# A change to a kernel

A Trainium2 kernel in Tile. Each change is traced through the code before it is run; then its result is given, and at the end why.

## The inputs

From the reference program:

~~~python
D_MODEL = 1024
BATCH = 1
SEQ = 512
DEPTH = 2
GRID_W = 64
HEAD_DIM = 64
NA_HEADS = (D_MODEL // 2) // HEAD_DIM
GQA_Q_HEADS = (D_MODEL // 2) // HEAD_DIM
GQA_KV_HEADS = GQA_Q_HEADS // 4
NA_KH_MAX = 8
NA_KW = 16
ROPE_THETA = 10000.0
Q_BLOCK = 128
NA_WIDTH = NA_HEADS * HEAD_DIM
GQA_WIDTH = GQA_Q_HEADS * HEAD_DIM
KV_WIDTH = GQA_KV_HEADS * HEAD_DIM
MIX_WIDTH = NA_WIDTH + GQA_WIDTH
IN_SPLITS = [NA_WIDTH, NA_WIDTH, NA_WIDTH, GQA_WIDTH, KV_WIDTH, KV_WIDTH]
IN_WIDTH = sum(IN_SPLITS)
IN_SPLIT_POINTS = [int(p) for p in np.cumsum(IN_SPLITS)[:-1]]
MEM_LEN = 256
MEM_HEADS = 4
MEM_HEAD_DIM = 128
MEM_WIDTH = MEM_HEADS * MEM_HEAD_DIM
D_FF = ((8 * D_MODEL // 3 + 127) // 128) * 128
CONV_W = 3
EPS = 1e-6
NEG_INF = -1e30
kernel_name = "hybrid_na_gqa_memxattn_convffn_encoder"
_drawn_inputs = setup_inputs
def setup_inputs(seed: int = 0) -> dict:
    key = jax.random.key(seed)
    ks = jax.random.split(key, 24)
    f32 = jnp.float32
    def normal(k, shape, scale):
        return jax.random.normal(k, shape, f32) * scale
    def gain(k, shape):
        return 1.0 + 0.02 * jax.random.normal(k, shape, f32)
    L = DEPTH
    return {
        "x": normal(ks[0], (BATCH, SEQ, D_MODEL), 1.0),
        "mem": normal(ks[1], (BATCH, MEM_LEN, D_MODEL), 1.0),
        "norm_mix": gain(ks[2], (L, D_MODEL)),
        "w_in": normal(ks[3], (L, D_MODEL, IN_WIDTH), D_MODEL ** -0.5),
        "na_rpb": normal(ks[4], (L, NA_HEADS, 2 * NA_KH_MAX - 1, 2 * NA_KW - 1), 0.1),
        "gqa_q_norm": gain(ks[5], (L, HEAD_DIM)),
        "gqa_k_norm": gain(ks[6], (L, HEAD_DIM)),
        "w_out": normal(ks[7], (L, MIX_WIDTH, D_MODEL), MIX_WIDTH ** -0.5),
        "norm_mem_q": gain(ks[8], (L, D_MODEL)),
        "norm_mem_kv": gain(ks[9], (L, D_MODEL)),
        "w_mem_q": normal(ks[10], (L, D_MODEL, MEM_WIDTH), D_MODEL ** -0.5),
        "w_mem_kv": normal(ks[11], (L, D_MODEL, 2 * MEM_WIDTH), D_MODEL ** -0.5),
        "w_mem_o": normal(ks[12], (L, MEM_WIDTH, D_MODEL), MEM_WIDTH ** -0.5),
        "norm_ffn": gain(ks[13], (L, D_MODEL)),
        "w_up": normal(ks[14], (L, D_MODEL, 2 * D_FF), D_MODEL ** -0.5),
        "conv_w": normal(ks[15], (L, CONV_W, 2 * D_FF), CONV_W ** -0.5),
        "conv_b": normal(ks[16], (L, 2 * D_FF), 0.02),
        "w_down": normal(ks[17], (L, D_FF, D_MODEL), D_FF ** -0.5),
        "norm_final": gain(ks[18], (D_MODEL,)),
    }
def setup_inputs(seed=0):
    import zlib
    import numpy as np
    out = dict(_drawn_inputs(seed))
    spreads = {}
    factors = {'norm_mix': 8.0,
     'na_rpb': 3.788,
     'gqa_q_norm': 8.0,
     'gqa_k_norm': 8.0,
     'norm_mem_q': 8.0,
     'norm_mem_kv': 8.0,
     'conv_b': 2.692,
     'norm_final': 2.91}
    for name, (base, spread) in spreads.items():
        noise = np.random.default_rng([zlib.crc32(name.encode()), seed]).standard_normal(out[name].shape)
        drawn = base * np.exp(spread * noise) if base else spread * noise
        out[name] = __import__('jax').numpy.asarray(drawn.astype(out[name].dtype))
    for name, factor in factors.items():
        out[name] = (out[name] * factor).astype(out[name].dtype)
    return out
~~~

## The kernel

This version passes the check below. Parts that the changes do not touch are left out, as marked.

~~~python
from contextlib import ExitStack
import numpy as np
import concourse.bass as bass
import concourse.tile as tile
from concourse import mybir
from concourse.masks import make_identity
from concourse._compat import with_exitstack
F32 = mybir.dt.float32
F32R = mybir.dt.float32r
AF = mybir.ActivationFunctionType
ALU = mybir.AluOpType
AX = mybir.AxisListType
PSUM = bass.MemoryType.PSUM
DRAM = bass.MemoryType.DRAM
P = 128
S = 512
D = 1024
DEPTH = 2
GW = 64
ROWS = 8
NB = S // P
KC = D // P
HD = 64
MEMN = 256
MB = MEMN // P
D_FF = 2816
NF = D_FF // P
GROUPS = [(0, 8), (8, 7), (15, 7)]
EPS = 1e-6
BIG = 3.0e38
MASKED = -1.0e30
WIN = [0, 64, 192, 256]
WTYPE = [0, 1, 1, 2]
NA_ORDER = [("q", 0), ("k", 0), ("q", 1), ("k", 1), ("v", 0), ("q", 2), ("k", 2), ("v", 1), ("q", 3), ("k", 3)]
G_MIX, G_MQ, G_MKV, G_FFN, CW, CB = 0, 8, 16, 24, 32, 32 + 6 * NF
NPAR = CB + 2 * NF
GQA_ORDER = ["k", 0, 1, "v", 2, 3]
NA_FILL = 2650
GQA_FILL = [3050] * 16 + [4500, 4500, 4500, 6000]
MEM_FILL = [1, 1, 1, 2, 1, 0, 0, 2, 0, 1, 2]
MEM_STEPS = [1, 0, 1, 1, 1, 1, 1, 1, 1] + [0] * 11
N_RAW, N_W, AHEAD, AHEAD_HELD, N_WARM, N_LATE, N_FIRST = 2, 4, 2, 5, 10, 4, 3
class InOrder:
    def __init__(self, tc, engine):
        self.tc, self.engine = tc, engine
    def __getattr__(self, name):
        op = getattr(self.engine, name)
        return lambda *a, **k: self.tc.keep_in_program_order(op(*a, **k))
class Counted(InOrder):
    ns = 0.0
    def matmul(self, out, lhsT, rhs, **k):
        n = 1
        for d in rhs.shape[1:]:
            n *= d
        self.ns += max(107.0, (n + 32) / 2.4)
        return self.tc.keep_in_program_order(self.engine.matmul(out, lhsT, rhs, **k))
class Free:
    def __init__(self, engine):
        self.engine = engine
    def __getattr__(self, name):
        return getattr(self.engine, name)
class PartsView:
    def __init__(self, parts, first):
        self.parts, self.first = parts, first
    def __getitem__(self, i):
        return self.parts[self.first + i]
class Late:
    def __init__(self):
        self.todo, self.ticking = [], False
    def __call__(self, n, fn):
        self.todo.append([n if self.ticking else n + 1, fn])
    def tick(self):
        for e in self.todo:
            e[0] -= 1
        now = [e for e in self.todo if e[0] <= 0]
        self.todo = [e for e in self.todo if e[0] > 0]
        self.ticking = True
        for _, fn in now:
            fn()
        self.ticking = False
    def flush(self):
        while self.todo:
            self.tick()
class Filler:
    def __init__(self, pe, late, *gens):
        self.pe, self.late, self.gens, self.owed, self.gate = pe, late, list(gens), 0.0, None
    def closed(self):
        return not self.gens or self.gate is not None and not self.gate()
    def step(self, n):
        while n > 0 and not self.closed():
            try:
                self.gate = next(self.gens[0])
                n -= 1
            except StopIteration:
                self.gens.pop(0)
            self.late.tick()
    def run(self, ns):
        self.owed += ns
        while self.owed > 0 and not self.closed():
            t = self.pe.ns
            self.step(1)
            self.owed -= self.pe.ns - t
    def finish(self):
        self.step(1 << 30)
        assert not self.gens
        self.late.flush()
def weave(n, steps, filler, quanta):
    last = max(st[0] for st in steps if st)
    for s in range(n + last):
        pieces = iter(quanta(s))
        for st in steps:
            if st is None:
                filler(next(pieces))
            elif 0 <= s - st[0] < n:
                st[1](s - st[0])
@with_exitstack
def encoder_kernel(ctx: ExitStack, tc: tile.TileContext, t: dict, out: bass.AP):
    nc = tc.nc
    PE, SP = Counted(tc, nc.tensor), InOrder(tc, nc.sync)
    late = Late()
    ACT_IN_ORDER = InOrder(tc, nc.scalar)
    ACT, DVE, POOL = Free(nc.scalar), Free(nc.vector), Free(nc.gpsimd)
    cpool = ctx.enter_context(tc.tile_pool(name="cpool", bufs=1))
    xpool = ctx.enter_context(tc.tile_pool(name="xpool", bufs=1))
    wpool = ctx.enter_context(tc.tile_pool(name="wpool", bufs=N_W))
    rpool = ctx.enter_context(tc.tile_pool(name="rpool", bufs=22))
    tpool = ctx.enter_context(tc.tile_pool(name="tpool", bufs=10))
    spool = ctx.enter_context(tc.tile_pool(name="spool", bufs=24))
    psum = ctx.enter_context(tc.tile_pool(name="psum", bufs=2, space=PSUM))
    uid = [0]
    def nm(s):
        uid[0] += 1
        return f"{s}_{uid[0]}"
    def rtile(shape, dt=F32R):
        return rpool.tile([P, *shape], dt, tag="r", name=nm("r"), padded_shape=[P, *pad(shape)])
    def pad(shape):
        n = 1
        for s in shape[1:]:
            n *= s
        return [1024 // n, *shape[1:]]
    def rpair():
        hl = rtile((2, S))
        return hl[:, 0, :], hl[:, 1, :]
    def tmp(shape=(S,)):
        return tpool.tile([P, *shape], F32, tag="t", name=nm("t"))
    def small(n):
        return spool.tile([P, n], F32, tag="s", name=nm("s"), padded_shape=[P, 16])
    def ps(tag, bufs):
        return psum.tile([P, S], F32, tag=tag, name=nm(tag), bufs=bufs)
    ps_mm = lambda: ps("mm", 4)
# ... lines 151 to 153 left out
    plan, raws, ready = [], [], []
    done = [0]
    def emit_raw():
        key, loads, nk, ncol, eng = plan[len(raws)]
        if eng[1:] == "x":
            raw = rtile((nk, ncol), F32)
        else:
            raw = wpool.tile([P, nk, ncol], F32, tag="raw", name=nm("raw"), bufs=N_RAW)
        for dst, src in loads:
            SP.dma_start(dst(raw), src)
        raws.append(raw)
    def emit_split(act=ACT, cuts=2):
# ... lines 166 to 173 left out
        else:
            hi = wpool.tile([P, nk, ncol], F32R, tag="hi", name=nm("hi"))
            lo = wpool.tile([P, nk, ncol], F32R, tag="lo", name=nm("lo"))
        for i in range(cuts):
            k = slice(nk * i // cuts, nk * (i + 1) // cuts)
            act.copy(hi[:, k], raw[:, k])
            (POOL if eng[0] == "P" else DVE).tensor_sub(lo[:, k], raw[:, k], f(hi)[:, k])
        ready.append((hi, lo))
    def get_w(key):
        n = done[0]
        assert plan[n][0] == key, (plan[n][0], key)
        ahead = n + 1 + AHEAD
        while ahead < min(len(plan), n + 1 + AHEAD_HELD) and plan[ahead][4][1:] == "r":
            ahead += 1
        while len(ready) < min(len(plan), ahead):
            while len(raws) < min(len(plan), len(ready) + N_RAW):
                emit_raw()
            emit_split()
        while len(raws) < min(len(plan), len(ready) + N_RAW):
            emit_raw()
        done[0] += 1
        w = ready[n]
        ready[n] = None
        return w
    def cols(key, w, k0, nk, c0, ncol, eng="P"):
        src = w[k0 * P : (k0 + nk) * P, c0 : c0 + ncol].rearrange("(k p) c -> p k c", p=P)
        if plan:
            loads = [(lambda r: r, src)]
        else:
            h = nk // 2
            loads = [(lambda r: r[:, :h], src[:, :h]), (lambda r: r[:, h:], src[:, h:])]
        plan.append((key, loads, nk, ncol, eng))
    def plan_up(l, j):
        cols(("up", j, 0), t["w_up"][l], 0, KC, P * j, P)
        cols(("up", j, 1), t["w_up"][l], 0, KC, D_FF + P * j, P)
    def plan_down(l, g):
        for m in range(KC):
            held = l + 1 == DEPTH and g + 1 == len(GROUPS) and m >= 2
            cols(("down", g, m), t["w_down"][l], *GROUPS[g], P * m, P, "Pr" if held else "P")
    def plan_memv(l, g):
        for kh in range(2):
            cols(("memv", g, kh), t["w_mem_kv"][l], 4 * kh, 4, 512 + 256 * g, 256)
    def plan_layer(l):
        w_in, w_out = t["w_in"][l], t["w_out"][l]
        for n, p in NA_ORDER:
            if n == "v":
                for kh in range(2):
                    cols((n, p, kh), w_in, 4 * kh, 4, 1024 + 256 * p, 256, "DP"[kh])
            else:
                eng = {("q", 0): "D", ("k", 0): "D", ("q", 1): "Dx"}.get((n, p), "P") if l == 0 else "P"
                cols((n, p), w_in, 0, KC, (0 if n == "q" else 512) + P * p, P, eng)
        for n, g in enumerate(GQA_ORDER):
            c = {"k": 2048, "v": 2176}.get(g)
            cols(("g", g), w_in, 0, KC, 1536 + P * g if c is None else c, P)
        for mp in range(4):
            cols(("outn", mp), w_out, 0, 4, 256 * mp, 256, "P")
        for m in range(4):
            cols(("memk", m), t["w_mem_kv"][l], 0, KC, P * m, P)
        for g in range(2):
            plan_memv(l, g)
        for mp in range(4):
            c = slice(256 * mp, 256 * mp + 256)
            plan.append((("outg", 0, mp), [
                (lambda r: r[0:64], w_out[512:768, c].rearrange("(k p) c -> p k c", p=64)),
                (lambda r: r[64:128], w_out[768:1024, c].rearrange("(k p) c -> p k c", p=64)),
            ], 4, 256, "P"))
        for h in range(4):
            cols(("memq", h), t["w_mem_q"][l], 0, KC, P * h, P)
        for mp in range(4):
            cols(("memo", 0, mp), t["w_mem_o"][l], 0, 4, 256 * mp, 256)
        for g, (j0, nj) in enumerate(GROUPS):
            for j in range(j0 + (g > 0), j0 + nj):
                plan_up(l, j)
            if g + 1 < len(GROUPS):
                plan_up(l, j0 + nj)
            plan_down(l, g)
    for l in range(DEPTH):
        plan_layer(l)
    def mm3(ps, ah, al, bh, bl, start, stop):
        PE.matmul(ps, ah, bh, start=start, stop=False)
        PE.matmul(ps, ah, bl, start=False, stop=False)
        PE.matmul(ps, al, bh, start=False, stop=stop)
    def gemm_T(ps, w, ops, ks, first, last, c=slice(0, P)):
        wh, wl = w
        for k in ks:
            mm3(ps, wh[:, k, c], wl[:, k, c], *ops[k], k == first, k == last)
    xT = [xpool.tile([P, S], F32, tag=f"x{c}", name=f"xT{c}") for c in range(KC)]
    par = cpool.tile([P, DEPTH, NPAR], F32, name="par")
    ones = cpool.tile([P, 1], F32, name="ones")
# ... lines 263 to 269 left out
    qkg = cpool.tile([P, DEPTH, 2], F32, name="qkg")
    gfin = cpool.tile([P, KC], F32, name="gfin")
    def load_parameters():
        SP.dma_start(par[:, 0, 8:], t["par"][:, 0, 8:])
        SP.dma_start(par[:, 1], t["par"][:, 1])
        SP.dma_start(qkg, t["qkg"])
        SP.dma_start(gfin, t["gfin"])
    ident = cpool.tile([P, P], F32, name="ident")
    make_identity(nc, ident)
    pairs = cpool.tile([P, 2], F32, name="pairs")
    nc.vector.memset(pairs, 0.0)
    for j in range(2):
        nc.vector.memset(pairs[64 * j : 64 * j + 64, j : j + 1], 1.0)
    mhalf = cpool.tile([P, 16], F32, name="mhalf")
    nc.vector.memset(mhalf, -0.5)
    def rsqrt(src, n, scale):
        v = small(n)
        DVE.tensor_scalar(v, src, scale, EPS, op0=ALU.mult, op1=ALU.add)
        r = small(n)
        POOL.tensor_tensor(r, v, mhalf[:, :n], op=ALU.pow)
        return r
    def row_rep(rstd, n, tag, bufs):
        pr = ps_t()
        for b in range(n):
            PE.matmul(pr[:, b * P : (b + 1) * P], rstd[:, b : b + 1].to_broadcast([P, P]), ident,
                      start=True, stop=True)
        rep = tpool.tile([P, n * P], F32, tag=tag, name=nm(tag), bufs=bufs)
        ACT.copy(rep, pr[:, : n * P])
        return rep
    class Norm:
        def __init__(self, gcol=None, l=None, cols=slice(0, S)):
            self.gcol, self.l, self.acc, self.last, self.cols, self.n = gcol, l, None, None, cols, cols.stop - cols.start
            if gcol is not None:
                self.hi, self.lo = [xpool.tile([P, KC, S], F32R, tag="xg", name=nm("xg"), bufs=2) for _ in range(2)]
                self.ops = [(self.hi[:, c, :], self.lo[:, c, :]) for c in range(KC)]
        def close(self, c, pm):
            DVE.tensor_add(pm, pm, xT[c])
            self.operand(c, src=pm)
            ACT.copy(xT[c], pm)
            self.square(c, src=pm)
        def operand(self, c, act=ACT, src=None):
            src = xT[c] if src is None else src
            g = par[:, self.l, self.gcol + c : self.gcol + c + 1]
            hi, lo = self.ops[c]
            act.activation(hi, src, AF.Copy, scale=g)
            DVE.scalar_tensor_tensor(lo, src, g, f(hi), op0=ALU.mult, op1=ALU.subtract)
        def square(self, c, act=ACT, eng=None, src=None):
            sq = tmp((self.n,))
            act.activation(sq, xT[c][:, self.cols] if src is None else src, AF.Square)
            eng = eng or (POOL if self.gcol is not None and c < KC - 1 else DVE)
            if self.acc is None:
                self.acc = sq
            elif c == KC - 1 and self.gcol is None:
                self.last = sq
            elif c == 1:
                acc = tpool.tile([P, self.n], F32, tag="acc", name=nm("acc"), bufs=1)
                eng.tensor_add(acc, self.acc, sq)
                self.acc = acc
            else:
                eng.tensor_add(self.acc, self.acc, sq)
        def stat(self):
            pv = ps_t()
            nb = self.n // P
            for b in range(nb):
                bs = slice(b * P, b * P + P)
                PE.matmul(pv[:, b : b + 1], self.acc[:, bs], ones, start=True, stop=self.last is None)
                if self.last is not None:
                    PE.matmul(pv[:, b : b + 1], self.last[:, bs], ones, start=False, stop=True)
            self.rstd = rsqrt(pv[:, 0:nb], nb, 1.0 / D)
        def spread(self):
            self.rep = row_rep(self.rstd, self.n // P, "rep", 1)
    def split_psum(hi, lo, ps, scale=None):
        if scale is None:
            ACT.copy(hi, ps)
            DVE.tensor_sub(lo, ps, f(hi))
        else:
            ACT.mul(hi, ps, scale)
            DVE.scalar_tensor_tensor(lo, ps, scale, f(hi), op0=ALU.mult, op1=ALU.subtract)
    def normalise(e, sums, col, eng=DVE):
        eng.tensor_scalar(e, e, sums[:, col : col + 1], 1.0, op0=ALU.mult, op1=ALU.mult)
    def fold(out, po, cs):
        th, o32 = tmp((2, 256)), tmp((256,))
        rows = [slice(64 * j, 64 * j + 64) for j in range(2)]
        for j, r in enumerate(rows):
            ACT.copy(th[r, j], po[64:128, j])
        for j, r in enumerate(rows):
            DVE.tensor_add(o32[r], po[0:64, j], th[r, j])
        ACT.copy(out[0][:, cs], o32)
        POOL.tensor_sub(out[1][:, cs], o32, f(out[0][:, cs]))
    def split_out(o32):
        hi, lo = rpair()
        ACT.copy(hi, o32)
        POOL.tensor_sub(lo, o32, f(hi))
        return hi, lo
    def load_mem():
        raw = [rtile((4, MEMN), F32) for _ in range(2)]
        for i in range(2):
            SP.dma_start(raw[i], t["memT"][i * 512 : (i + 1) * 512, :].rearrange("(k p) n -> p k n", p=P))
        return raw
    mops = []
    def memory_prepare(l, raw=None):
        mops.clear()
        if raw is None:
            raw = load_mem()
            yield
            yield
        for c in range(KC):
            if c % 2 == 0:
# ... lines 378 to 386 left out
    mem_rstd = cpool.tile([P, MB], F32, name="mem_rstd")
    mem_rep = cpool.tile([P, MEMN], F32, name="mem_rep")
# ... lines 389 to 391 left out
        acc = tmp((2, MEMN))
# ... lines 393 to 405 left out
        pr = ps_t()
# ... lines 407 to 414 left out
    nn = Norm(G_MIX, 0)
# ... lines 416 to 421 left out
    for l in range(DEPTH):
# ... lines 423 to 425 left out
        def load_bias(p):
            bias[p] = [rtile((4, 256), F32) for _ in range(2)]
            for j in range(2):
                SP.dma_start(bias[p][j][:, 0:3, :], t["bias"][l, 2 * p + j])
        def project_first():
            w, pms = {}, {}
            for u, k0, k1 in ((0, 0, 2), (1, 0, 2), (0, 2, 4), (1, 2, 4), (2, 0, 4), (0, 4, 6),
                              (1, 4, 6), (2, 4, 6), (0, 6, 8), (1, 6, 8), (2, 6, 8)):
                if u not in w:
                    w[u], pms[u] = get_w(NA_ORDER[u]), ps_mm()
                gemm_T(pms[u], w[u], xg, range(k0, k1), 0, KC - 1)
            load_bias(0)
            load_parameters()
            mix.stat()
            def evict():
                mix.spread()
                for u in range(3):
                    split_qk(*NA_ORDER[u], pms[u])
            late(1, evict)
            yield
        qk, held = {}, []
        def project_qk(n, p):
            w = get_w((n, p))
            pm = ps_mm()
            gemm_T(pm, w, xg, range(0, 4), 0, KC - 1)
            yield
            gemm_T(pm, w, xg, range(4, 8), 0, KC - 1)
            if (n, p) == ("q", 0):
                mix.stat()
                held.append(pm)
            elif (n, p) == ("k", 0):
                mix.spread()
                split_qk("q", 0, held.pop())
                split_qk("k", 0, pm)
            else:
                split_qk(n, p, pm)
            yield
        def split_qk(n, p, pm):
            if n == "q":
                DVE.scalar_tensor_tensor(pm, pm, HD**-0.5, mix.rep, op0=ALU.mult, op1=ALU.mult)
                st = rtile((2, S))
                qk[n, p] = [st[:, j] for j in range(2)]
                split_q(pm, st)
                return
            DVE.tensor_mul(pm, pm, mix.rep)
            kt = [rtile((2, S)) for _ in range(2)]
            qk[n, p] = [kt[j][:, part] for part in range(2) for j in range(2)]
            split_k(pm, kt, (l, p) == (0, 0))
        def split_k(pm, kt, near):
            rows = [(slice(64 * j, 64 * j + 64), slice(64 - 64 * j, 128 - 64 * j)) for j in range(2)]
            for k, (r, o) in zip(kt, rows):
                ACT.copy(k[r, 0], pm[r])
                if near:
                    ACT.copy(k[o, 0], pm[r])
            for k, (r, o) in zip(kt, rows):
                DVE.tensor_sub(k[r, 1], pm[r], f(k[r, 0]))
                if near:
                    DVE.tensor_sub(k[o, 1], pm[r], f(k[r, 0]))
            def double():
                for k, (r, o) in zip(kt, rows):
                    SP.dma_start(f(k[o]), f(k[r]))
            if not near:
                late(1, double)
        def split_q(pm, st):
            halves = [(st[:, j], slice(64 * j, 64 * j + 64), slice(64 - 64 * j, 128 - 64 * j)) for j in range(2)]
            for v, r, o in halves:
                ACT.copy(v[r], pm[r])
            for v, r, o in halves:
                DVE.tensor_sub(v[o], pm[r], f(v[r]))
        vblk = [None, None]
        def project_v(g):
            w = [get_w(("v", g, kh)) for kh in range(2)]
            vs = [rtile((2, 4, P)) for _ in range(4)]
            vblk[g] = {P * b: vs[b // 2][:, b % 2] for b in range(NB)}
            vblk[g].update({P * b + 64: vs[2 + b // 2][:, b % 2] for b in range(NB - 1)})
            for b in range(NB):
                pm = ps_mm()[:, :256]
                bs = slice(b * P, b * P + P)
# ... lines 504 to 506 left out
                v = vblk[g][P * b]
                split_psum(v[:, :, 0:HD], v[:, :, HD:P], pm.rearrange("p (h d) -> p h d", d=HD), mix.rstd[:, b : b + 1])
                if b > 0:
                    o = vblk[g][P * b - 64]
                    ACT.copy(o[0:64], vblk[g][P * b - P][64:128])
                    ACT.copy(o[64:128], v[0:64])
                yield
        na = {}
        parts = [None] * 8
        def na_scores(u):
            p, bp = divmod(u, 2)
            if bp == 0 and p + 1 < 4:
                load_bias(p + 1)
            qst, kst = qk["q", p], qk["k", p]
            sc = [ps_s().rearrange("p (i n) -> p i n", i=2) for _ in range(2)]
            for i in range(2):
                b = 2 * bp + i
                qs, ks = slice(b * P, b * P + P), slice(WIN[b], WIN[b] + 256)
                for j in range(2):
                    for part in range(2):
                        PE.matmul(sc[j][:, i, :], qst[j][:, qs], kst[2 * part + j][:, ks], start=part == 0, stop=part == 1)
            nmx, sums = small(4), small(4)
            es = [tmp((2, 256)) for _ in range(2)]
            for j in range(2):
                for i in range(2):
# ... lines 532 to 542 left out
        def na_normalise(u):
            es, sums = na[u]
            DVE.reciprocal(sums, sums)
            for j in range(2):
                for i in range(2):
                    if i or j:
                        normalise(es[j][:, i, :], sums, 2 * j + i, POOL)
                    else:
                        ACT.activation(es[j][:, i, :], es[j][:, i, :], AF.Copy, scale=sums[:, 2 * j + i : 2 * j + i + 1])
            na[u] = es
        def na_transpose(u):
            es = na[u]
            pts = []
            for j in range(2):
                tr = ps_t()
                for i in range(2):
                    for c in range(2):
                        PE.transpose(tr[:, (2 * i + c) * P : (2 * i + c + 1) * P], es[j][:, i, c * P : (c + 1) * P], ident)
                pt = rtile((2, S))
                split_psum(pt[:, 0, :], pt[:, 1, :], tr)
                pts.append(pt)
            na[u] = pts
        o32s = {}
        def na_values(u):
            p, bp = divmod(u, 2)
            pts = na.pop(u)
            if bp == 0:
                o32s[p] = tmp()
            th, tt = tmp((2, 2, P)), tmp((2, 2, P))
            for j in range(2):
                po = ps_mm().rearrange("p (i n q) -> p i n q", i=2, n=2)
                for i in range(2):
                    b = 2 * bp + i
                    for c in range(2):
                        PE.matmul(po[:, i], vblk[p // 2][WIN[b] + P * c][:, 2 * (p % 2) + j, :],
                                  pts[j][:, :, (2 * i + c) * P : (2 * i + c + 1) * P], start=c == 0, stop=c == 1)
                r = slice(64 * j, 64 * j + 64)
# ... lines 580 to 582 left out
            if bp == 1:
                parts[p] = split_out(o32s.pop(p))
                bias[p] = None
                del qk["q", p], qk["k", p]
# ... lines 587 to 589 left out
        def gqa_tables():
            for i in range(2):
                POOL.tensor_mul(gtab[0][:, i], gtab[0][:, i], mix.rep)
            r2.append(small(NB))
            POOL.tensor_mul(r2[0], mix.rstd, mix.rstd)
        def gqa_project(g):
            w = get_w(("g", g))
            pm = ps_mm()
            for h in range(2):
                gemm_T(pm, w, xg, range(4 * h, 4 * h + 4), 0, KC - 1)
                if h == 0:
                    yield
            if g == "v":
                gqa_v(pm)
            else:
                gqa_rope(g, pm)
            yield
        def gqa_v(pm):
            u = tmp()
            DVE.tensor_mul(u, pm, mix.rep)
            def turn():
                tr = ps_t()
                for b in range(NB):
                    PE.transpose(tr[:, b * P : (b + 1) * P], u[:, b * P : (b + 1) * P], ident)
                gvt.append(rtile((NB, 2, P)))
                split_psum(gvt[0][:, :, :, 0:HD], gvt[0][:, :, :, HD:P], tr.rearrange("p (b h d) -> p b h d", b=NB, h=2))
            late(1, turn)
        def gqa_rope(g, pm):
            gain = qkg[:, l, 0:1] if g != "k" else qkg[:, l, 1:2]
            xs, xr, sq = tmp(), tmp(), tmp()
            ACT.activation(xs, pm, AF.Copy, scale=gain)
            ACT.activation(sq, pm, AF.Square)
            DVE.scalar_tensor_tensor(pm, pm, gain, gtab[0][:, 0], op0=ALU.mult, op1=ALU.mult)
            def rotate():
                for i in range(4):
                    SP.dma_start(xr[32 * i : 32 * i + 32], xs[32 * (i ^ 1) : 32 * (i ^ 1) + 32])
                POOL.tensor_mul(xr, xr, gtab[0][:, 1])
                u = tmp()
                DVE.tensor_add(u, pm, xr)
                pv = ps_t()
                for b in range(NB):
                    PE.matmul(pv[:, 2 * b : 2 * b + 2], sq[:, b * P : (b + 1) * P], pairs, start=True, stop=True)
                v, r = small(2 * NB), small(2 * NB)
                DVE.tensor_tensor(v.rearrange("p (b j) -> p b j", j=2), pv[:, 0 : 2 * NB].rearrange("p (b j) -> p b j", j=2),
                                  r2[0].unsqueeze(2).to_broadcast([P, NB, 2]), op=ALU.mult)
                DVE.tensor_scalar(v, v, *((1.0 / HD, EPS) if g == "k" else (1.0, EPS * HD)), op0=ALU.mult, op1=ALU.add)
                POOL.tensor_tensor(r, v, mhalf[:, : 2 * NB], op=ALU.pow)
                rows = tmp()
                POOL.tensor_copy(rows.rearrange("p (b d) -> p b d", d=HD), r.unsqueeze(2).to_broadcast([P, 2 * NB, HD]))
                late(1, lambda: norm(u, rows))
            def norm(u, rows):
                pr = ps_mm()
                for b in range(NB):
                    PE.matmul(pr[:, b * P : (b + 1) * P], rows[:, b * P : (b + 1) * P], ident, start=True, stop=True)
                DVE.tensor_mul(pr, u, pr)
                if g == "k":
                    gk.extend(rtile((2, S)) for _ in range(2))
                    split_k(pr, gk, False)
                else:
                    gq[g] = rtile((2, S))
                    split_q(pr, gq[g])
            late(1, rotate)
        ga, gpt = {}, {}
        def gqa_scores(u):
            i, b = divmod(u, NB)
            qs = slice(b * P, b * P + P)
            assert gq[i] is not None and gk and gvt
            sc = [ps_s() for _ in range(2)]
            for j in range(2):
                for part in range(2):
                    PE.matmul(sc[j], gq[i][:, j, qs], gk[j][:, part], start=part == 0, stop=part == 1)
            nmx, sums = small(2), small(2)
            es = []
            for j in range(2):
                c = slice(j, j + 1)
                DVE.tensor_reduce(nmx[:, c], sc[j], axis=AX.X, op=ALU.max, negate=True)
                e = tmp()
                ACT.activation(e, sc[j], AF.Exp, bias=nmx[:, c], accum_out=sums[:, c])
                es.append(e)
            ga[u] = es, sums
        def gqa_normalise(u):
            es, sums = ga[u]
            DVE.reciprocal(sums, sums)
            for j in range(2):
                normalise(es[j], sums, j, POOL)
            ga[u] = es
        def gqa_transpose_p(u):
            es = ga.pop(u)
            ib = u % 2
            if ib == 0:
                w = xpool.tile([P, KC, S], F32R, tag="xg", name=nm("xg"), bufs=2)
                w = w.rearrange("p (j n a) q -> p j n (a q)", j=2, n=2)
                gpt[u // 2] = [[w[:, j, n].rearrange("p (b i q) -> p b i q", i=2, q=P) for n in range(2)] for j in range(2)]
            for j in range(2):
                tr = ps_t()
                for k in range(NB):
                    PE.transpose(tr[:, k * P : (k + 1) * P], es[j][:, k * P : (k + 1) * P], ident)
                hi, lo = (v[:, :, ib, :] for v in gpt[u // 2][j])
                split_psum(hi, lo, tr.rearrange("p (k n) -> p k n", n=P))
        gpo, whole = {}, [False] * 4
        def gqa_values(u, j):
            if u % 2 == 0:
# ... lines 692 to 695 left out
            po, pts = gpo[u], gpt[u // 2]
            for k in range(NB):
                for n in range(2):
                    PE.matmul(po[:, j], gvt[0][:, k, j, :], pts[j][n][:, k].rearrange("p i n -> p (i n)"),
                              start=k == 0 and n == 0, stop=k == NB - 1 and n == 1)
            if j == 0:
                return
            del gpo[u], gpt[u // 2]
            if bp == 0:
                parts[4 + i] = rpair()
            fold(parts[4 + i], po, slice(256 * bp, 256 * bp + 256))
            whole[i] = bp == 1
        def out_na():
            for m in range(KC):
                if m % 2 == 0:
                    w = get_w(("outn", m // 2))
                pm = ps_mm()
                c = slice(P * (m % 2), P * (m % 2) + P)
                gemm_T(pm, w, parts[0:4], range(0, 2), 0, 3, c)
                yield
                gemm_T(pm, w, parts[0:4], range(2, 4), 0, 3, c)
                DVE.tensor_add(xT[m], xT[m], pm)
                yield
        def close_rows(name, ops, ready, norm):
            w = [get_w((name, 0, m)) for m in range(2)]
            rows = []
            yield lambda: ready(1)
            for m in range(3):
                rows.append((ps_mm(), w[m // 2], slice(P * (m % 2), P * (m % 2) + P)))
                gemm_T(*rows[m][:2], ops, range(2), 0, 3, rows[m][2])
                yield
            yield lambda: ready(2)
            for pm, ws, c in rows:
                gemm_T(pm, ws, ops, [2], 0, 3, c)
            yield lambda: ready(3)
            norm = norm()
            for m in range(KC):
                if m < 3:
                    pm, ws, c = rows[m]
                    gemm_T(pm, ws, ops, [3], 0, 3, c)
                else:
                    if m >= 4 and m % 2 == 0:
                        w.append(get_w((name, 0, m // 2)))
                    pm = ps_mm()
                    gemm_T(pm, w[m // 2], ops, range(4), 0, 3, slice(P * (m % 2), P * (m % 2) + P))
                norm.close(m, pm)
        memk, memv = [], []
        def memory_keys():
            yield lambda: len(mops) == KC
            for h in range(4):
                if h % 2 == 0:
                    kt = rtile((2, 2, MEMN))
                    memk.extend((kt[:, i, 0, :], kt[:, i, 1, :]) for i in range(2))
                pm = ps_mm()[:, :MEMN]
                gemm_T(pm, get_w(("memk", h)), mops, range(KC), 0, KC - 1)
                u = tmp((MEMN,))
                DVE.tensor_mul(u, pm, mem_rep)
                ACT.copy(memk[h][0], u)
                DVE.tensor_sub(memk[h][1], u, f(memk[h][0]))
                yield
        def memory_values(g):
            if g == 0:
                memv.extend(rpair() for _ in range(MB))
            w = [get_w(("memv", g, kh)) for kh in range(2)]
            for b in range(MB):
                pm = ps_mm()[:, :256]
                bs = slice(b * P, b * P + P)
                for k in range(KC):
                    wh, wl = (v[:, k % 4, :] for v in w[k // 4])
                    mm3(pm, mops[k][0][:, bs], mops[k][1][:, bs], wh, wl, k == 0, k == KC - 1)
                c = slice(256 * g, 256 * g + 256)
                split_psum(memv[b][0][:, c], memv[b][1][:, c], pm, mem_rstd[:, b : b + 1])
                yield
        if l > 0:
            load_bias(0)
        units = [project_v(p) if n == "v" else project_qk(n, p) for n, p in NA_ORDER]
        nns = []
        attn_fill = Filler(
            PE, late, *([project_first(), *units[3:]] if l == 0 else units), *[gqa_project(g) for g in GQA_ORDER],
            out_na(), memory_keys(), memory_values(0), memory_values(1), close_rows("outg", PartsView(parts, 4), lambda k: whole[k], lambda: nns.append(Norm(G_MQ, l)) or nns[0]))
        attn_fill.step(N_FIRST if l == 0 else N_FIRST + 5)
        def na_quanta(s):
            if s == 3:
                gtab.append(rtile((2, S), F32))
                SP.dma_start(gtab[0], t["rope"])
                gqa_tables()
            return [NA_FILL] * 3
        weave(8, [(2, na_transpose), None, (1, na_normalise), (0, na_scores), None, (2, na_values), None], attn_fill.run, na_quanta)
        ms = Filler(PE, late, mem_stat() if l == 0 else memory_prepare(l))
        def gqa_quanta(s):
            ms.step(MEM_STEPS[s])
            return [GQA_FILL[s]]
        weave(4 * NB, [(2, gqa_transpose_p), (1, gqa_normalise), (0, gqa_scores), (3, lambda u: gqa_values(u, 0)),
                       (4, lambda u: gqa_values(u, 1)), None], attn_fill.run, gqa_quanta)
        attn_fill.finish()
        nn = nns[0]
        mq = nn
        mqs, ma, mpt, mo, unscaled = [None] * 4, {}, {}, [None] * 4, []
        def mem_query(h, pm):
            DVE.scalar_tensor_tensor(pm, pm, 128.0**-0.5, mq.rep, op0=ALU.mult, op1=ALU.mult)
            mqs[h] = rpair()
            split_psum(*mqs[h], pm)
        def mem_project(*heads):
            ws, pms = {}, {}
            for ks in (range(0, KC - 2, 2), range(KC - 2, KC, 2)):
                for h in heads:
                    if h not in ws:
                        ws[h], pms[h] = get_w(("memq", h)), ps_mm()
                    for k in ks:
                        gemm_T(pms[h], ws[h], mq.ops, range(k, k + 2), 0, KC - 1)
                        if k + 2 == KC and unscaled is not None:
                            unscaled.append((h, pms[h]))
                        elif k + 2 == KC:
                            mem_query(h, pms[h])
                        yield
        def mem_scores(u):
            h, bp = divmod(u, 2)
            sc = ps_s().rearrange("p (i n) -> p i n", i=2)
            for i in range(2):
                qs = slice((2 * bp + i) * P, (2 * bp + i + 1) * P)
                mm3(sc[:, i, :], *(v[:, qs] for v in mqs[h]), *memk[h], True, True)
            nmx, sums = small(2), small(2)
            DVE.tensor_reduce(nmx, sc, axis=AX.X, op=ALU.max, negate=True)
            e = tmp((2, 256))
            for i in range(2):
                ACT.activation(e[:, i, :], sc[:, i, :], AF.Exp, bias=nmx[:, i : i + 1], accum_out=sums[:, i : i + 1])
            ma[u] = e, sums
        def mem_normalise(u):
            e, sums = ma[u]
            DVE.reciprocal(sums, sums)
            for i in range(2):
                normalise(e[:, i, :], sums, i)
            ma[u] = e
        def mem_transpose(u):
            h, bp = divmod(u, 2)
            e = ma.pop(u)
            if bp == 0:
                mpt[h] = [rtile((2, NB, P)) for _ in range(2)]
            tr = ps_t()
            for i in range(2):
                for c in range(2):
                    PE.transpose(tr[:, (2 * c + i) * P : (2 * c + i + 1) * P], e[:, i, c * P : (c + 1) * P], ident)
            hi, lo = (v[:, :, 2 * bp : 2 * bp + 2, :] for v in mpt[h])
            split_psum(hi, lo, tr.rearrange("p (c i n) -> p c i n", c=2, i=2))
        def mem_values(u):
            h, bp = divmod(u, 2)
            if bp == 0:
                return
            ph, pl = mpt.pop(h)
            po = ps_mm()
            for c in range(2):
                vh, vl = (v[:, h * P : (h + 1) * P] for v in memv[c])
                mm3(po, vh, vl, ph[:, c].rearrange("p b n -> p (b n)"), pl[:, c].rearrange("p b n -> p (b n)"), c == 0, c == 1)
            mo[h] = rpair()
            split_psum(*mo[h], po)
        nn = Norm(G_FFN, l)
        fill = Filler(PE, late, mem_project(0, 1), mem_project(2), mem_project(3), close_rows("memo", mo, lambda k: mo[k] is not None, lambda: nn))
        fill.step(7)
        mq.stat()
        fill.step(2)
        mq.spread()
        for h, pm in unscaled:
            mem_query(h, pm)
        unscaled = None
        fill.step(1)
        weave(8, [(2, mem_transpose), (1, mem_normalise), (0, mem_scores), (3, mem_values), None], fill.step,
              lambda s: [MEM_FILL[s]])
        fill.finish()
        ffn = nn
        acts = {}
        def up_project(j, side):
            pm = ps_mm()
            gemm_T(pm, get_w(("up", j, side)), ffn.ops, range(KC), 0, KC - 1)
            return pm
        def up_first():
            ws, us = [], []
            for side in range(2):
                ws.append(get_w(("up", 0, side)))
                us.append(ps_mm())
                gemm_T(us[side], ws[side], ffn.ops, range(KC - 1), 0, KC - 1)
            for side in range(2):
                gemm_T(us[side], ws[side], ffn.ops, [KC - 1], 0, KC - 1)
                if side == 0:
                    ffn.stat()
            us1 = [up_project(1, 0)]
            ffn.spread()
            up_finish(0, us)
            us1.append(up_project(1, 1))
            up_finish(1, us1)
        def up(j):
            up_finish(j, [up_project(j, side) for side in range(2)])
        def up_finish(j, us):
            for side in range(2):
                u = tmp()
                DVE.tensor_mul(u, us[side], ffn.rep)
                us[side] = u
            cs = []
            for side in range(2):
                ch = side * NF + j
                u = us[side]
                w = [par[:, l, CW + i * 2 * NF + ch : CW + i * 2 * NF + ch + 1] for i in range(3)]
                cc = tmp()
                ACT.activation(cc, u, AF.Identity, bias=par[:, l, CB + ch : CB + ch + 1], scale=w[1])
                for wi, dst, src in (
# ... lines 900 to 933 left out
        def down_last(g):
# ... lines 935 to 937 left out
            def scale(half, m):
                xc = xT[m][:, 256 * half : 256 * half + 256]
                POOL.tensor_scalar(xc, xc, gfin[:, m : m + 1], 1.0, op0=ALU.mult, op1=ALU.mult)
            def finish(norm):
                norm.spread()
                y = [rtile((4, 256), F32) for _ in range(2)]
                for k in range(KC):
                    yk, xk = y[k // 4][:, k % 4], xT[k][:, norm.cols]
                    if k in scaled:
                        POOL.tensor_mul(yk, xk, norm.rep)
                    else:
                        DVE.scalar_tensor_tensor(yk, xk, gfin[:, k : k + 1], norm.rep, op0=ALU.mult, op1=ALU.mult)
                for k in range(0, KC, 2):
                    SP.dma_start(out[k * P : (k + 2) * P, norm.cols].rearrange("(k p) n -> p k n", p=P),
                                 y[k // 4][:, k % 4 : k % 4 + 2])
# ... lines 953 to 991 left out
def _head_order():
    return np.arange(HD).reshape(2, 2, HD // 4).transpose(1, 0, 2).reshape(HD)
def _rope_tables():
    tok = np.arange(S)
    col, row = tok // ROWS, tok % ROWS
    pos = np.stack([row, col], axis=-1).astype(np.float32)
    nf = HD // 4
    inv = np.float32(10000.0) ** (-np.arange(nf, dtype=np.float32) / np.float32(nf))
    ang = (pos[:, :, None] * inv.astype(np.float32)).astype(np.float32)
    c, s = np.cos(ang).reshape(S, 2 * nf).T, np.sin(ang).reshape(S, 2 * nf).T
    tab = np.stack([np.concatenate([c, c, c, c]), np.concatenate([-s, s, -s, s])], axis=1)
    return np.ascontiguousarray(tab.astype(np.float32))
def _in_order():
    order = _head_order()
    heads = [1536 + HD * h for p in range(4) for h in (p, p + 4)] + [2048, 2048 + HD]
    return np.concatenate([np.arange(1536), *[h + order for h in heads], np.arange(2176, 2304)])
def _bias_index():
    q = np.arange(P)
    k = np.arange(256)
    ro = (k % ROWS)[None, :] - (q % ROWS)[:, None] + ROWS - 1
    ci = np.empty((P, 3, 256), np.int64)
    for y, (q0, k0) in enumerate(((0, 0), (16, 8), (48, 32))):
        qc, kc = q0 + q // ROWS, k0 + k // ROWS
        s0 = np.clip(qc - 8, 0, GW - 16)[:, None]
        dc = kc[None, :] - qc[:, None]
        ci[:, y] = np.where((kc >= s0) & (kc < s0 + 16), dc + 15, 31)
    return np.broadcast_to(ro[:, None, :], ci.shape), ci
def kernel(**inputs):
# ... lines 1020 to 1022 left out
    L = DEPTH
    def chunks(v):
        return v.reshape(L, -1, P).transpose(2, 0, 1)
    order = _head_order()
    arrays = {
# ... lines 1028 to 1034 left out
        "qkg": np.stack([np.tile(a[n][:, order], 2).T for n in ("gqa_q_norm", "gqa_k_norm")], axis=2),
# ... lines 1036 to 1044 left out
    t = {n[3:]: nc.dram_tensor(n, v.shape, mybir.dt.from_np(v.dtype), kind="ExternalInput").ap() for n, v in arrays.items()}
    out = nc.dram_tensor("out_0", (D, S), F32, kind="ExternalOutput").ap()
# ... lines 1047 to 1052 left out
~~~

## The check

Each version is built for the chip and then run in the instruction-level simulator with its race detector on. The run must end, and the outputs must be finite and agree with the reference within bounds. A version can fail by a data race, a semaphore race, a deadlock, NaN or inf, wrong values, a read of memory that it has not written, or a refusal by the build. The simulator fills memory that was never written with NaN and refuses most reads of bytes that still belong to an earlier tile. Tile gives a tile its slot at its first write; tiles of one tag take their slots in the order in which the code first writes them, while other ready work may be reordered; a deadlock over slots is found when the kernel is built.

## Change 1, to the kernel above

~~~diff
--- before.py
+++ after.py
@@ -36,10 +36,10 @@
 NPAR = CB + 2 * NF
 GQA_ORDER = ["k", 0, 1, "v", 2, 3]
 NA_FILL = 2650
-GQA_FILL = [3050] * 16 + [4500, 4500, 4500, 6000]
+GQA_FILL = [2950] * 16 + [3000, 3000, 3000, 2900]
 MEM_FILL = [1, 1, 1, 2, 1, 0, 0, 2, 0, 1, 2]
 MEM_STEPS = [1, 0, 1, 1, 1, 1, 1, 1, 1] + [0] * 11
-N_RAW, N_W, AHEAD, AHEAD_HELD, N_WARM, N_LATE, N_FIRST = 2, 4, 2, 5, 10, 4, 3
+N_RAW, N_W, AHEAD, AHEAD_HELD, N_WARM, N_LATE, N_FIRST = 3, 4, 2, 5, 10, 4, 3
 class InOrder:
     def __init__(self, tc, engine):
         self.tc, self.engine = tc, engine
@@ -229,14 +229,15 @@
             cols(("outn", mp), w_out, 0, 4, 256 * mp, 256, "P")
         for m in range(4):
             cols(("memk", m), t["w_mem_kv"][l], 0, KC, P * m, P)
-        for g in range(2):
-            plan_memv(l, g)
+        plan_memv(l, 0)
         for mp in range(4):
             c = slice(256 * mp, 256 * mp + 256)
             plan.append((("outg", 0, mp), [
                 (lambda r: r[0:64], w_out[512:768, c].rearrange("(k p) c -> p k c", p=64)),
                 (lambda r: r[64:128], w_out[768:1024, c].rearrange("(k p) c -> p k c", p=64)),
             ], 4, 256, "P"))
+            if mp == 0:
+                plan_memv(l, 1)
         for h in range(4):
             cols(("memq", h), t["w_mem_q"][l], 0, KC, P * h, P)
         for mp in range(4):
@@ -322,7 +323,7 @@
             elif c == KC - 1 and self.gcol is None:
                 self.last = sq
             elif c == 1:
-                acc = tpool.tile([P, self.n], F32, tag="acc", name=nm("acc"), bufs=1)
+                acc = tmp((self.n,))
                 eng.tensor_add(acc, self.acc, sq)
                 self.acc = acc
             else:
@@ -485,7 +486,7 @@
                 for k, (r, o) in zip(kt, rows):
                     SP.dma_start(f(k[o]), f(k[r]))
             if not near:
-                late(1, double)
+                late(2, double)
         def split_q(pm, st):
             halves = [(st[:, j], slice(64 * j, 64 * j + 64), slice(64 - 64 * j, 128 - 64 * j)) for j in range(2)]
             for v, r, o in halves:
@@ -613,7 +614,7 @@
                     PE.transpose(tr[:, b * P : (b + 1) * P], u[:, b * P : (b + 1) * P], ident)
                 gvt.append(rtile((NB, 2, P)))
                 split_psum(gvt[0][:, :, :, 0:HD], gvt[0][:, :, :, HD:P], tr.rearrange("p (b h d) -> p b h d", b=NB, h=2))
-            late(1, turn)
+            late(2, turn)
         def gqa_rope(g, pm):
             gain = qkg[:, l, 0:1] if g != "k" else qkg[:, l, 1:2]
             xs, xr, sq = tmp(), tmp(), tmp()
@@ -624,8 +625,7 @@
                 for i in range(4):
                     SP.dma_start(xr[32 * i : 32 * i + 32], xs[32 * (i ^ 1) : 32 * (i ^ 1) + 32])
                 POOL.tensor_mul(xr, xr, gtab[0][:, 1])
-                u = tmp()
-                DVE.tensor_add(u, pm, xr)
+                DVE.tensor_add(xr, pm, xr)
                 pv = ps_t()
                 for b in range(NB):
                     PE.matmul(pv[:, 2 * b : 2 * b + 2], sq[:, b * P : (b + 1) * P], pairs, start=True, stop=True)
@@ -634,21 +634,20 @@
                                   r2[0].unsqueeze(2).to_broadcast([P, NB, 2]), op=ALU.mult)
                 DVE.tensor_scalar(v, v, *((1.0 / HD, EPS) if g == "k" else (1.0, EPS * HD)), op0=ALU.mult, op1=ALU.add)
                 POOL.tensor_tensor(r, v, mhalf[:, : 2 * NB], op=ALU.pow)
-                rows = tmp()
-                POOL.tensor_copy(rows.rearrange("p (b d) -> p b d", d=HD), r.unsqueeze(2).to_broadcast([P, 2 * NB, HD]))
-                late(1, lambda: norm(u, rows))
-            def norm(u, rows):
+                POOL.tensor_copy(sq.rearrange("p (b d) -> p b d", d=HD), r.unsqueeze(2).to_broadcast([P, 2 * NB, HD]))
+                late(3, norm)
+            def norm():
                 pr = ps_mm()
                 for b in range(NB):
-                    PE.matmul(pr[:, b * P : (b + 1) * P], rows[:, b * P : (b + 1) * P], ident, start=True, stop=True)
-                DVE.tensor_mul(pr, u, pr)
+                    PE.matmul(pr[:, b * P : (b + 1) * P], sq[:, b * P : (b + 1) * P], ident, start=True, stop=True)
+                DVE.tensor_mul(pr, xr, pr)
                 if g == "k":
                     gk.extend(rtile((2, S)) for _ in range(2))
                     split_k(pr, gk, False)
                 else:
                     gq[g] = rtile((2, S))
                     split_q(pr, gq[g])
-            late(1, rotate)
+            late(2, rotate)
         ga, gpt = {}, {}
         def gqa_scores(u):
             i, b = divmod(u, NB)
@@ -716,25 +715,28 @@
                 gemm_T(pm, w, parts[0:4], range(2, 4), 0, 3, c)
                 DVE.tensor_add(xT[m], xT[m], pm)
                 yield
-        def close_rows(name, ops, ready, norm):
-            w = [get_w((name, 0, m)) for m in range(2)]
-            rows = []
+        def close_rows(name, n, ops, ready, norm, *between):
+            w, rows = [], []
             yield lambda: ready(1)
-            for m in range(3):
+            for m in range(n):
+                if m % 2 == 0:
+                    w.append(get_w((name, 0, m // 2)))
                 rows.append((ps_mm(), w[m // 2], slice(P * (m % 2), P * (m % 2) + P)))
                 gemm_T(*rows[m][:2], ops, range(2), 0, 3, rows[m][2])
                 yield
             yield lambda: ready(2)
             for pm, ws, c in rows:
                 gemm_T(pm, ws, ops, [2], 0, 3, c)
+            for gen in between:
+                yield from gen
             yield lambda: ready(3)
             norm = norm()
             for m in range(KC):
-                if m < 3:
+                if m < n:
                     pm, ws, c = rows[m]
                     gemm_T(pm, ws, ops, [3], 0, 3, c)
                 else:
-                    if m >= 4 and m % 2 == 0:
+                    if m // 2 == len(w):
                         w.append(get_w((name, 0, m // 2)))
                     pm = ps_mm()
                     gemm_T(pm, w[m // 2], ops, range(4), 0, 3, slice(P * (m % 2), P * (m % 2) + P))
@@ -772,7 +774,9 @@
         nns = []
         attn_fill = Filler(
             PE, late, *([project_first(), *units[3:]] if l == 0 else units), *[gqa_project(g) for g in GQA_ORDER],
-            out_na(), memory_keys(), memory_values(0), memory_values(1), close_rows("outg", PartsView(parts, 4), lambda k: whole[k], lambda: nns.append(Norm(G_MQ, l)) or nns[0]))
+            out_na(), memory_keys(), memory_values(0),
+            close_rows("outg", 2, PartsView(parts, 4), lambda k: whole[k], lambda: nns.append(Norm(G_MQ, l)) or nns[0],
+                       memory_values(1)))
         attn_fill.step(N_FIRST if l == 0 else N_FIRST + 5)
         def na_quanta(s):
             if s == 3:
@@ -849,7 +853,7 @@
             mo[h] = rpair()
             split_psum(*mo[h], po)
         nn = Norm(G_FFN, l)
-        fill = Filler(PE, late, mem_project(0, 1), mem_project(2), mem_project(3), close_rows("memo", mo, lambda k: mo[k] is not None, lambda: nn))
+        fill = Filler(PE, late, mem_project(0, 1), mem_project(2), mem_project(3), close_rows("memo", 3, mo, lambda k: mo[k] is not None, lambda: nn))
         fill.step(7)
         mq.stat()
         fill.step(2)
~~~

### Trace

1. Hunks in order.
 - Constants: `GQA_FILL` is lowered; `N_RAW` goes 2→3, so tag `raw` gets a third 4 KiB slot.
 - Plan: `memv` group 1 moves behind `("outg", 0, 0)`.
 - `Norm.square`: `acc` moves from its own tag to tag `t` (10 slots).
 - `split_k`: `late(1, double)` becomes `late(2, double)`.
 - `gqa_v`: `late(2, turn)`.
 - `gqa_rope`: `u` is folded into `xr` and `rows` into `sq`; `late(3, norm)`, `late(2, rotate)`.
 - `close_rows`: gets a row count `n` and inner generators; outg uses n=2 with `memory_values(1)` inside, memo uses n=3.

2. Space, in bytes per partition.
 - wpool: 3·4096 + 8·4096 = 45056. rpool: 22·4096 = 90112. tpool: 20480 + 2048 for `rep`. spool: 1536. xpool: 16384 + 32768.
 - Printed cpool tiles, padded: par 1664, ident 512, mem_rep 1024, mhalf 64, five small ones 160, together 3424.
 - The sum is 211808 against about 212992 (the Trainium skill's SBUF page: about 208 KiB usable). Lines 263 to 269 are left out, so the last bytes, about 1,200, cannot be settled. The printed tiles fit.

3. Do plan order and `get_w` order agree? The plan gives memv0 (two), outg0, memv1 (two), outg1, outg2, outg3. `close_rows` with n=2 takes outg0 at m=0, then `memory_values(1)` takes two, then `m // 2 == len(w)` takes outg1 at m=2 (1==1), outg2 at m=4, outg3 at m=6. With n=3, memo takes 0 at m=0, 1 at m=2, 2 at m=4, 3 at m=6. The assertion holds.

4. Weight slots. With outg0 held, `get_w` for the second memv1 tile emits the outg2 split, a fifth tile for four slots. The memv1 or outg0 slots are freed by matmuls that do not need outg2, and no DMA needed by those matmuls follows on SP. This wait resolves.

5. `acc` in tag `t`. It lives from chunk 1 to `stat`. After outg, only `mem_project` precedes `mq.stat()`, and its queries are held in `unscaled`, so no t tile is needed there. No trouble in that stretch; `down` is partly left out.

6. Ticks. A call outside a tick stores n+1, and the same step's tick takes one off. A generator's StopIteration gives an extra tick. So `late(2, rotate)` from unit g's second half fires after the first half of the next unit. `late(3, norm)`, set inside a tick, fires after the first half of the unit after that. Before the change both fired one unit or so earlier.

7. Is everything emitted before use? Filler costs: `project_qk` is 24·226.67 = 5440; `project_v` is 4·2880 = 11520 (lines 504 to 506 are left out; 24 matmuls of 256 columns taken, as in `memory_values`); rotate and norm are 428 each. After the initial steps, v0, q2, k2, v1, q3, k3 total 44800. The k3 `double` fires at 47520. `na_scores(6)` follows 19 pieces, 50350, so it reads written halves. `turn` fires near 71848 of 79500, before `gqa_scores(0)`. The asserts hold.

8. Tag `t` during the overlap of attention and rope. Cumulative filler after 44800:
 - k: 47520, 50240.
 - unit 0: 53388 (with rotate k), 56108.
 - unit 1: 59684 (with norm k, rotate 0), 62404.
 At s=7, `na_values(5)` follows 7·3+2 = 23 pieces, 60950. As 59684 < 60950, unit 1's second half has run and the filler stands at 62404, before v's first half.

9. Live t tiles there:
 - `es` of u=6 and u=7: four. u=5 was transposed at the start of s=7; u=6 is transposed only at s=8.
 - `o32s[2]`, made at u=4 and handed over by `split_out` at the end of `na_values(5)`: one.
 - `sq` and `xr` of unit 0, both read by its `norm`, not yet emitted: two.
 - `xs` and `sq` of unit 1, written by `gqa_rope`: two.
 That is nine of ten. `th, tt = tmp((2, 2, P)), tmp((2, 2, P))` asks for two more, so one of them has no slot. Under the old delays rotate 0 and norm 0 had both fired by then, leaving only unit 1's two tiles: 7 + 2 = 9.

10. Can some tile be freed first? What each needs, `sq` of unit 1 apart (it needs the matmuls of its own `rotate` and `norm` on PE):
 - `es`: transposes on PE at s=8.
 - `sq`, `xr` of unit 0: the `norm(0)` matmuls on PE, and the multiply after them.
 - `xs` of unit 1: the rotate DMAs, which first write `xr` of unit 1. That is a later t tile and cannot get its slot before the waiting one.
 - `o32s[2]`: the output of this same `na_values`.
 So PE must go on past the values matmuls.

11. Does PE get that far? `PE = Counted(tc, ...)` keeps program order. Tag `mm` has four banks. `pm` of unit 1 is held until `DVE.tensor_add(xr, pm, xr)` in rotate 1. The two `po` of `na_values(5)` wait for the combination through `th` and `tt` (lines 580 to 582 are left out; both tiles are created only to take `po` to `o32s`). The third piece at s=7 raises the budget to 63600 > 62404, so v's first half runs and opens `pm` of v, the fourth bank.

12. The tick after v's first half calls `norm(0)` before `rotate(1)`, being earlier in `todo`. It does `pr = ps_mm()`: a fifth bank.
 - `pm` of v needs its second half, later on PE.
 - `pm` of unit 1 needs `xr` 1, behind the waiting t tile.
 - each `po` needs that t tile.
 - the t tile needs `norm(0)` or the s=8 transposes, both at or behind the blocked matmul on PE.
 The cycle is closed. Reordering ACT, DVE or POOL work does not open it, since PE and SP are in program order.

13. PSUM later: outg's two rows, one `gpo` and one memv `pm` make four, with no fifth held. `xr` as input and output of one add has identical elements; `sq` is overwritten after its matmul reads, which Tile orders.

14. Weighing. The plan order, late emissions and visible space hold. The fault met first is the slot cycle between tags `t` and `mm` at `na_values(5)` and `norm(0)`, already in layer 0. It follows from the fixed order of first writes. The left-out combining lines are the main uncertainty. The forecast is a deadlock over slots, found at build.

Verdict before the run: it deadlocks (chance of passing: 24 in 100).

### Result

The version deadlocked.

~~~text
DeadlockException: Deadlock detected!
Tile t_238_1390 (needed by I-1397, InstTensorTensor from kernel.py::582) is waiting for a slot of tag 't' of pool 'tpool' (bufs=10); all of that tag's slots are held by t_204_1232, t_205_1233, t_206_1242, t_212_1273, t_213_1274, t_232_1361, t_233_1362, t_234_1383, t_236_1385, t_237_1389.
Tile mm_246_1432 (needed by I-1433, InstMatmult from kernel.py::56) is waiting for a slot of tag 'mm' of pool 'psum' (bufs=4); all of that tag's slots are held by mm_221_1302, mm_239_1391, mm_240_1398, mm_245_1419.
Tile hi_276_1587 (needed by I-1589, InstTensorCopy from kernel.py::179) is waiting for a slot of tag 'hi' of pool 'wpool' (bufs=4); all of that tag's slots are held by hi_193_1177, hi_218_1294, hi_242_1411, hi_256_1495.
If the tiles on a line above must be live at the same time, raise bufs= for their tag or give some of them another tag.
  line 1051, in kernel: with tile.TileContext(nc, schedule_with_timeline_sim=True) as tc:
~~~

## Trying a fix

Steps 9 to 12 found it: t_238_1390 is `tt` of `na_values(5)`; mm_246_1432 is `pr` of `norm(0)`. Unit 0's `xr` and `sq`, t_212_1273 and t_213_1274, await that `norm`, which `late(3, norm)` puts behind v's mm_245_1419.

~~~diff
--- before.py
+++ after.py
@@ -636,5 +636,5 @@
                 POOL.tensor_tensor(r, v, mhalf[:, : 2 * NB], op=ALU.pow)
                 POOL.tensor_copy(sq.rearrange("p (b d) -> p b d", d=HD), r.unsqueeze(2).to_broadcast([P, 2 * NB, HD]))
-                late(3, norm)
+                late(1, norm)
             def norm():
                 pr = ps_mm()
~~~

`norm(0)` now fires in the tick after unit 1's second half, before `na_values(5)`. Its `pr` finds a bank beside unit 1's `pm`, and its work releases `xr` and `sq`, so seven held t tiles plus `th` and `tt` make nine of ten. The space total is unchanged. `gk` and `gq` take r slots earlier than in the failing version, but not earlier than in the passing one. The left-out down projection with `acc` in tag `t`, and outg's bank count, could still hide a fault. Chance of passing: 70 in 100.

The patched version passed the check.

The pass confirms that moving `norm` nearer to `rotate` opens the cycle; it does not prove each count, and the patched version was not run on a chip. The patch cures the fault for the check. It gives up the change's longer gap between `rotate` and `norm`, and keeps the other delays and the reuse of `xr` and `sq`. By the code, `late(2, norm)` would also fire before v's first half, untested.

## Why change 1 failed

The deciding rule is that tiles of one tag get their slots in the order of their first writes in the code, which the check's text states. A wait for a slot therefore resolves only if the work that frees it can still run. PE in program order makes emission order decide that. Before the change `norm` came one tick after `rotate`, so the tiles that `norm` reads, then `u` and `rows`, now `xr` and `sq`, were spent before the next unit but one opened a bank.

On a chip. The build stops while the instructions are being ordered, so no program exists and nothing reaches a chip.

The trace in hindsight. Steps 9 to 12 decided it, and the message bears out their counts of the `t` and `mm` tiles.

Step 6, "Before the change both fired one unit or so earlier", is false for `rotate`: it moved by one tick, from the end of its unit to after the next first half. Only `norm` moved a whole unit, three ticks.

Step 10, "`es`: transposes on PE at s=8", holds for u=6 only; u=7 is transposed at s=9. Neither alters the finding.

Step 13 guessed that `gpo` takes one bank; those lines are left out. Step 11 inferred what lines 580 to 582 do; the message settles that line 582 needs the second of the two tiles. The patched version's pass shows that no deadlock follows in the left-out down projection either.

To carry over. When a change delays emission or reuses scratch tiles for longer, count the live tiles of each tag at the tightest point. Where they do not all fit, check that the work that frees one can still run: neither it nor what stands before it on an engine kept in program order may need a slot, of any tag, that is held by work waiting for those tiles.
